# A change to a kernel

A Trainium2 kernel in raw Bass. Each change is traced through the code before it is run; then its result is given, and at the end why.

## The inputs

From the reference program:

~~~python
D_MODEL = 1024
BATCH = 1
SEQ = 512
DEPTH = 2
MEM_LEN = 256
D_FF = ((8 * D_MODEL // 3 + 255) // 256) * 256
D_MIX = D_MODEL
W_A = 3 * D_MIX // 8
W_B = 3 * D_MIX // 8
W_C = D_MIX - W_A - W_B
RG_BLOCK = 64
RG_HEADS = W_A // RG_BLOCK
RG_CONV_K = 4
RG_C = 8.0
GLA_HEADS = 4
GLA_DV = W_B // GLA_HEADS
GLA_DK = GLA_DV // 2
GLA_RANK = 16
GLA_TAU = 16.0
GLA_CHUNK = 64
CONV_K = 31
CONV_GROUPS = 4
XA_HEADS = 4
XA_HEAD_DIM = D_MODEL // XA_HEADS
ALPHA = (2.0 * DEPTH) ** 0.25
BETA = (8.0 * DEPTH) ** -0.25
EPS = 1e-5
SPLIT_SIZES = (W_A, W_A, GLA_HEADS * GLA_DK, GLA_HEADS * GLA_DK, W_B, W_B, GLA_RANK, 2 * W_C)
N_IN_COLS = 2 * W_A + 2 * GLA_HEADS * GLA_DK + 2 * W_B + GLA_RANK + 2 * W_C
kernel_name = "hybrid_rglru_gla_conformer_deepnorm"
~~~

The reference program's inputs, by name, type and shape:

~~~text
x: float32 [1, 512, 1024]
mem: float32 [1, 256, 1024]
ffn1_w_in: float32 [2, 1024, 5632]
ffn1_w_out: float32 [2, 2816, 1024]
ln1_g: float32 [2, 1024]
ln1_b: float32 [2, 1024]
mix_w_in: float32 [2, 1024, 2448]
rg_conv_w: float32 [2, 4, 384]
rg_conv_b: float32 [2, 384]
rg_w_r: float32 [2, 6, 64, 64]
rg_b_r: float32 [2, 384]
rg_w_i: float32 [2, 6, 64, 64]
rg_b_i: float32 [2, 384]
rg_lambda: float32 [2, 384]
gla_w_gate: float32 [2, 16, 192]
gla_b_gate: float32 [2, 192]
gla_norm_g: float32 [2, 96]
cv_dw_w: float32 [2, 31, 256]
cv_dw_b: float32 [2, 256]
cv_gn_g: float32 [2, 256]
cv_gn_b: float32 [2, 256]
mix_w_out: float32 [2, 1024, 1024]
ln2_g: float32 [2, 1024]
ln2_b: float32 [2, 1024]
xa_w_q: float32 [2, 1024, 1024]
xa_w_kv: float32 [2, 1024, 2048]
xa_w_o: float32 [2, 1024, 1024]
ln3_g: float32 [2, 1024]
ln3_b: float32 [2, 1024]
ffn2_w_in: float32 [2, 1024, 5632]
ffn2_w_out: float32 [2, 2816, 1024]
ln4_g: float32 [2, 1024]
ln4_b: float32 [2, 1024]
~~~

## The kernel

This version passes the check below. Parts that the changes do not touch are left out, as marked.

~~~python
import concourse.bass as bass
from concourse import mybir
from contextlib import ExitStack
F32 = mybir.dt.float32
F32R = mybir.dt.float32r
U32 = mybir.dt.uint32
ALU = mybir.AluOpType
ACT = mybir.ActivationFunctionType
AX = mybir.AxisListType
LAYERS = 2
SEQ = 512
D = 1024
MEM = 256
D_FF = 2816
P = 128
KT = D // P
FT = D_FF // P
TT = SEQ // P
ALPHA = (2.0 * LAYERS) ** 0.25
EPS = 1e-5
W_A, W_B, W_C = 384, 384, 256
AT, CT = W_A // P, W_C // P
RG_K, CONV_K = 4, 31
HEADS, DK, DV, RANK, CHUNK = 4, 48, 96, 16, 64
NCHUNK = SEQ // CHUNK
LR_ROW = DV
MIXK = AT + HEADS + CT
# ... lines 28 to 30 left out
RAW, SPLIT = 4, 2
S_IN = (0, 120)
S_OUT = (44, 164)
S_MIX, S_MIXOUT, S_KV, S_Q, S_AO = 60, 80, 88, 104, 112
SLOTS = 180
# ... lines 36 to 58 left out
NC_ = 1153
# ... lines 60 to 72 left out
def hybrid_decoder(nc, x_in, mem_in, consts_in, vecs_in, mats_in, w_in1, w_out1, w_in2, w_out2,
                   w_mix, w_v, w_mixout, w_kv, w_q, w_o, out):
    ctx = ExitStack()
    with ctx:
        def sb(name, shape, dt=F32):
            return ctx.enter_context(nc.sbuf_tensor(name, shape, dt))
        def sem(name):
            return ctx.enter_context(nc.semaphore(name))
        x = sb("x", [P, KT, SEQ])
        act_hi = sb("act_hi", [P, MIXK, SEQ], F32R)
# ... lines 83 to 86 left out
        work = sb("work", [P, 4, SEQ])
        consts = sb("consts", [P, NC_])
        vecs = sb("vecs", [P, NV])
        mats = sb("mats", [P, 1024])
        small = sb("small", [P, 48])
# ... lines 92 to 94 left out
        with ExitStack() as part:
            h_hi = part.enter_context(nc.sbuf_tensor("h_hi", [P, FT, SEQ], F32R))
            h_lo = part.enter_context(nc.sbuf_tensor("h_lo", [P, FT, SEQ], F32R))
        with ExitStack() as part:
            tmp = part.enter_context(nc.sbuf_tensor("tmp", [P, 2 * FT * SEQ], F32))
        with ExitStack() as part:
# ... lines 101 to 104 left out
            with ExitStack() as inner:
                mem_raw = inner.enter_context(nc.sbuf_tensor("mem_raw", [P, KT, MEM], F32))
                mem_hi = inner.enter_context(nc.sbuf_tensor("mem_hi", [P, KT, MEM], F32R))
                mem_lo = inner.enter_context(nc.sbuf_tensor("mem_lo", [P, KT, MEM], F32R))
# ... lines 109 to 118 left out
        psum = ctx.enter_context(nc.psum_tensor("psum", [P, 8, SEQ], F32))
# ... lines 120 to 125 left out
        average = consts[:, C_AVG:C_AVG + 1]
        zsum, zsqsum = work[:, 0, :], work[:, 1, :]
        def zsq(m):
            return work[:, 2 + m % 2, :]
# ... lines 130 to 147 left out
        v_tok = tmp[:, 32 * SEQ:35 * SEQ].rearrange("p (t e) -> p t e", t=TT)
        k_tok = tmp[:, 35 * SEQ:37 * SEQ].rearrange("p (t e) -> p t e", t=TT)
# ... lines 150 to 156 left out
        RS = [tile(13), tile(14)]
        def mixed_tile(k):
            kind, i = MIX_ORDER[k]
            t = {"r": XC, "c": CC, "h": OO}[kind][i]
# ... lines 161 to 167 stand in the diff
        slot_split = sem("slot_split")
        slot_multiplied = sem("slot_multiplied")
        eps_set = sem("eps_set")
        x_hi_made = sem("x_hi_made")
        x_split = sem("x_split")
        gate_silu = sem("gate_silu")
        h_made = sem("h_made")
        h_split = sem("h_split")
        z_added = sem("z_added")
        z_squared = sem("z_squared")
        z_summed = sem("z_summed")
        stats_ready = sem("stats_ready")
# ... lines 180 to 182 left out
        ident_made = sem("ident_made")
# ... lines 184 to 187 left out
        lam_log, lam_q, lam_tanh, lam_ready = (sem("lam_log"), sem("lam_q"), sem("lam_tanh"),
# ... lines 189 to 209 left out
        mixed_hi, mixed_split = sem("mixed_hi"), sem("mixed_split")
# ... lines 211 to 219 left out
        ctx_ready, ctx_hi_made, ctx_split = sem("ctx_ready"), sem("ctx_hi_made"), sem("ctx_split")
        out_stored = sem("out_stored")
        pool_wait_carrier, dve_wait_carrier = sem("pool_wait_carrier"), sem("dve_wait_carrier")
        def bank(b, rows=P, cols=SEQ):
            return psum[0:rows, b, 0:cols]
# ... lines 225 to 232 stand in the diff
                sp.dma_start(raw[:, j, 0:width], src).then_inc(raw_loaded[j], 16)
            def stage(dram, layer, s0, n, width):
                with sp.Fori(0, n // RAW) as it:
                    for j in range(RAW):
                        load(dram, layer, it * RAW + (s0 + j), it * RAW + j, j, n, width)
            with sp.Fori(0, LAYERS) as layer:
                stage(w_in1, layer, S_IN[0], 44, 8 * P)
                stage(w_out1, layer, S_OUT[0], 16, 11 * P)
                for s in range(20):
                    if V_SLOT <= s < V_SLOT + 2:
                        load(w_v, layer, S_MIX + s, s - V_SLOT, s % RAW, 2, 12 * P)
                    else:
                        i = s if s < V_SLOT else s - 2
                        load(w_mix, layer, S_MIX + s, i, s % RAW, 18, 8 * P)
                for s in range(8):
                    if s == RAW:
                        sp.wait_ge(mixed_split, layer * MIXK + MIXK)
                        sp.dma_start(mem_raw[:, :, :], mem_in).then_inc(mem_loaded, 16)
                    load(w_mixout, layer, S_MIXOUT + s, s, s % RAW, 8, MIXK * P)
                stage(w_kv, layer, S_KV, 16, 8 * P)
                stage(w_q, layer, S_Q, 8, 8 * P)
                stage(w_o, layer, S_AO, 8, 8 * P)
                stage(w_in2, layer, S_IN[1], 44, 8 * P)
                stage(w_out2, layer, S_OUT[1], 16, 11 * P)
            for part in range(4):
                sp.wait_ge(x_hi_made, KT + LAYERS * 4 * KT - KT + 2 * (part + 1))
                sp.dma_start(out[:, 2 * part:2 * part + 2, :],
                             x[:, 2 * part:2 * part + 2, :]).then_inc(out_stored, 16)
            sp.wait_ge(out_stored, 64)
        @block.gpsimd
        def _(pool):
            pool.sem_inc(slot_split, RAW)
            def split(layer, s, j, width):
                pool.wait_ge(w_hi_made, layer * (SLOTS - 2) + s - 1)
                r = j % SPLIT
                nc.gpsimd.tensor_tensor(w_lo[:, r, 0:width], raw[:, j, 0:width],
                                        w_hi[:, r, 0:width].bitcast(F32),
                                        ALU.subtract).then_inc(slot_split, 1)
            def split_first(layer, s):
                pool.wait_ge(raw_loaded[s], (layer * (SLOTS // RAW) + 1) * 16)
                pool.wait_ge(slot_multiplied, layer * SLOTS + s + 1)
                pool.sem_inc(pool_wait_carrier, 1)
# ... lines 275 to 277 left out
                nc.gpsimd.tensor_tensor(w_lo[:, s, 0:KT * P], src,
                                        w_hi[:, s, 0:KT * P].bitcast(F32),
                                        ALU.subtract).then_inc(slot_split, 1)
# ... lines 281 to 284 left out
            def split_x(layer, c):
                for k in range(KT):
                    pool.wait_ge(x_hi_made, layer * 4 * KT + c * KT + k + 1)
                    nc.gpsimd.tensor_tensor(act_lo[:, k, :], x[:, k, :],
                                            act_hi[:, k, :].bitcast(F32),
                                            ALU.subtract).then_inc(x_split, 1)
            def ffn(layer, f, c):
                s0 = S_IN[f]
                for j in range(RAW):
                    if j == SPLIT:
                        split_x(layer, c)
                    if f == 0 and j < SPLIT:
                        split_first(layer, j)
                    else:
                        split(layer, s0 + j, j, slot_width(s0))
                rest(layer, s0, 44, 1)
                rest(layer, S_OUT[f], 16, 0)
            with pool.Fori(0, LAYERS) as layer:
                ffn(layer, 0, 0)
                for s in range(20):
                    if s == SPLIT:
                        split_x(layer, 1)
                    split(layer, S_MIX + s, s % RAW, slot_width(S_MIX + s))
                for s in range(8):
                    if s == SPLIT:
                        for k in range(MIXK):
                            pool.wait_ge(mixed_hi, layer * MIXK + k + 1)
                            rows = mixed_rows(k)
                            nc.gpsimd.tensor_tensor(act_lo[0:rows, k, :], mixed_tile(k),
                                                    act_hi[0:rows, k, :].bitcast(F32),
                                                    ALU.subtract).then_inc(mixed_split, 1)
                    split(layer, S_MIXOUT + s, s % RAW, slot_width(S_MIXOUT))
                for s in range(8):
                    if s == 6:
                        split_x(layer, 2)
                    split(layer, S_KV + s, s % RAW, slot_width(S_KV))
                rest(layer, S_KV, 16, 2)
                rest(layer, S_Q, 8, 0)
                rest(layer, S_AO, 8, 0)
                ffn(layer, 1, 3)
# ... lines 325 to 332 stand in the diff
                return nc.tensor.matmul(o, a_lo, b_hi, start=False, stop=stop)
            def weight(r, u, rows=P):
                return (w_hi[0:rows, r, u * P:(u + 1) * P], w_lo[0:rows, r, u * P:(u + 1) * P])
            def act(k, rows=P):
# ... lines 337 to 367 stand in the diff
                        for part in range(2):
                            c = 8 * part + TT * a + t
                            last = nc.tensor.matmul(psum[:, 4 + a, t * P:(t + 1) * P],
                                                    small_split[:, c:c + 1].to_broadcast([P, P]),
                                                    ident_r[:, :], start=part == 0,
                                                    stop=part == 1)
                last.then_inc(bcast_ready, 1)
            def ffn(layer, f, c, n):
                base = layer * (2 * FT) + f * FT
                def pair(i, j, p0, first):
                    s = p0
# ... lines 379 to 416 stand in the diff
                    n = [t[0:2] for t in MIX_TILES].index((kind, i))
                    _, _, by_act, by_dve = MIX_TILES[n]
                    if by_act:
                        pe.wait_ge(evac, E + by_act)
# ... lines 421 to 429 stand in the diff
                for i in range(2):
                    project("ca", i)
                pe.wait_ge(vectors_loaded, layer * 32 + 32)
                for t in range(AT):
                    pe.wait_ge(xc_ready, layer * AT + t + 1)
                    for g in range(2):
# ... lines 436 to 438 left out
                        nc.tensor.matmul(bank(4 + n % 4), mats[:, (AT * g + t) * P:][:, 0:P],
# ... lines 440 to 444 left out
                for g in range(2):
                    last = nc.tensor.matmul(bank(6 + g),
# ... lines 447 to 451 left out
                for s in range(2):
                    slot_ready(layer, S_MIX + V_SLOT + s)
                    r = (V_SLOT + s) % SPLIT
                    for u in range(4):
                        k = 4 * s + u
                        for t in range(TT):
                            cols = slice(t * P, (t + 1) * P)
                            last = passes(bank(4 + t, P, W_B),
# ... lines 460 to 463 left out
                    last.then_inc(slot_multiplied, 1)
# ... lines 465 to 514 left out
                def group_norm(t, source, ready, signal):
# ... lines 516 to 518 left out
                    nc.tensor.matmul(bank(GN_BANK[t]), block64, source[t],
                                     start=True, stop=True).then_inc(signal, 1)
                def rms(h):
# ... lines 522 to 526 left out
                    nc.tensor.matmul(bank(4 + h % 2, DV), ones96, OSQ[h][0:DV, :],
# ... lines 528 to 541 left out
                output(3)
                rms(0)
                rms(1)
                pe.wait_ge(gn_root, layer * CT + 2)
                project("ya", 2)
# ... lines 547 to 552 stand in the diff
                pe.wait_ge(mem_split, layer + 1)
                def k_tile(m):
                    if m < 2:
# ... lines 556 to 564 stand in the diff
                k_tile(2)
                bcast(layer, 1)
                for m in range(3, KT):
                    k_tile(m)
                for half in range(2):
                    pe.wait_ge(kv_read, layer * 12 + 8 + 2 * half)
                    for s in range(4):
                        slot_ready(layer, S_KV + 8 + 4 * half + s)
                        for u in range(2):
                            k = 2 * s + u
                            for m in range(2):
                                last = passes(bank(2 + m), mem_hi[:, k, m * P:(m + 1) * P],
                                              mem_lo[:, k, m * P:(m + 1) * P],
                                              w_hi[:, s % SPLIT, u * SEQ:(u + 1) * SEQ],
                                              w_lo[:, s % SPLIT, u * SEQ:(u + 1) * SEQ],
                                              k == 0, k == KT - 1)
                        last.then_inc(slot_multiplied, 1)
# ... lines 582 to 589 stand in the diff
                    if h >= 1:
                        pe.wait_ge(exp_ready, layer * XH + h)
                    for t in range(TT):
                        o = psum[:, 2 + t // 2, t % 2 * MEM:(t % 2 + 1) * MEM]
                        cols = slice(t * P, (t + 1) * P)
                        for u in range(2):
                            k = 2 * h + u
                            last = passes(o, q_hi[:, k, cols], q_lo[:, k, cols],
                                          kT_hi[:, k, :], kT_lo[:, k, :], u == 0, u == 1)
                    last.then_inc(qk_ready, 1)
                def turn(h):
# ... lines 601 to 603 left out
                    for t in range(TT):
                        for m in range(2):
                            last = nc.tensor.transpose(psum[:, 4 + m, t * P:(t + 1) * P],
                                                       probs[:, h % 2, t, m * P:(m + 1) * P], ident)
                    last.then_inc(pT_ready, 1)
                def context(h):
                    pe.wait_ge(pT_split, layer * XH + h + 1)
                    for e in range(2):
                        if h >= 1:
                            pe.wait_ge(ctx_split, layer * KT + 2 * h - 1 + e)
                        cols = slice((2 * h + e) * P, (2 * h + e + 1) * P)
                        for m in range(2):
                            last = passes(bank(6 + e), v_hi[:, m, cols], v_lo[:, m, cols],
# ... lines 617 to 627 left out
                        q_tile(2 * h + 4)
                scores(XH - 1)
                context(XH - 2)
                def context_arrived(k):
                    if k == 2:
# ... lines 633 to 642 stand in the diff
            with pe.Fori(0, LAYERS) as layer:
                ffn(layer, 0, 0, 0)
                mixer(layer)
                attention(layer)
                ffn(layer, 1, 3, 3)
        @block.scalar
        def _(act):
            act.sem_inc(gate_silu, 2)
# ... lines 651 to 663 stand in the diff
                    act.wait_ge(raw_loaded[place], (layer * (SLOTS // RAW) + rnd + 1) * 16)
                    A(w_hi[:, place % SPLIT, 0:width], raw[:, place, 0:width],
                      ACT.Copy).then_inc(w_hi_made, 1)
# ... lines 667 to 673 stand in the diff
                        if last:
                            step(layer, s0 + it * RAW + j)
                        else:
# ... lines 677 to 683 stand in the diff
                body(n // RAW - 1, adv(n // RAW - 1, True))
            def squares(layer, n, s0, per_tile, between=None):
                A(small[:, 46:47], small[:, 47:48], ACT.Sqrt)
                def body(it, adv):
                    for j in range(RAW // per_tile):
                        for r in range(per_tile):
                            adv(j * per_tile + r)
                        m = it * (RAW // per_tile) + j
                        z = layer * 4 * KT + m + n * KT
                        act.wait_ge(z_added, z + (2 + 1))
                        act.wait_ge(z_summed, z + 1)
                        A(zsq(j), x[:, bass.ds(m, 1), :].rearrange("p a s -> p (a s)"),
                          ACT.Square).then_inc(z_squared, 1)
                rounds(layer, s0, KT * per_tile, body, between)
            def root(layer, n):
                act.wait_ge(var_ready, layer * 4 + n + 1)
                A(small[:, 16:20], small[:, 12:16], ACT.Sqrt).then_inc(std_ready, 1)
                if n >= 2:
                    A(small[:, 46:47], small[:, 47:48], ACT.Silu)
            def affine(layer, n, k):
                act.wait_ge(y_centered, layer * 4 * KT + n * KT + k + 1)
                c = V_LN + 16 * n + k
                A(x[:, k, :], x[:, k, :], ACT.Identity, bias=vec(c + 8), scale=vec(c))
                act.drain()
# ... lines 708 to 735 stand in the diff
                    step(layer, S_MIX + MIX_SLOT[kind, i])
                    return bank([t[0:2] for t in MIX_TILES].index((kind, i)) % 4)
                def l(n):
                    return lam[:, n * AT:(n + 1) * AT]
                for t in range(AT):
                    A(xa_pad[:, t, RG_K - 1:], read("xa", t), ACT.Copy).then_inc(evac, 1)
                for t in range(CT):
                    A(CC[t], read("cg", t), ACT.Sigmoid).then_inc(evac, 1)
                for t in range(CT):
                    step(layer, S_MIX + MIX_SLOT["ca", t])
                for t in range(AT):
                    for g, (dst, c) in enumerate(((RR, V_BR), (II, V_BI))):
                        n = 2 * t + g
                        act.wait_ge(rg_gate_ready, layer * 6 + n + 1)
                        A(dst[t], bank(4 + n % 4), ACT.Sigmoid, bias=vec(c + t)).then_inc(
# ... lines 751 to 753 left out
                for t in range(AT):
                    A(TH[t], RR[t], ACT.Tanh, scale=l(11)[:, t:t + 1])
                A(KK[0], read("k", 0), ACT.Copy).then_inc(evac, 1)
                for t in range(AT):
                    A(EE[t], RR[t], ACT.Exp, scale=l(12)[:, t:t + 1])
                act.drain()
                A(KK[1], read("k", 1), ACT.Copy).then_inc(evac, 1)
                for t in range(AT):
                    A(RR[t], TH[t], ACT.Sqrt).then_inc(rg_factors, 1)
                A(QQ[0], read("q", 0), ACT.Copy).then_inc(evac, 1)
# ... lines 764 to 766 left out
                A(QQ[1], read("q", 1), ACT.Copy).then_inc(evac, 1)
# ... lines 768 to 776 left out
                for g in range(2):
                    A(CU[g], CU[g], ACT.Ln, bias=1.0).then_inc(gla_log, 1)
                A(GG[1][0:DV, :], read("g", 1)[0:DV, :], ACT.Silu).then_inc(evac, 1)
                for g in range(2):
# ... lines 781 to 783 left out
                    A(GP[g], GP[g], ACT.Exp, scale=1 / 16).then_inc(gla_exp, 1)
                for s in range(2):
                    step(layer, S_MIX + V_SLOT + s)
                for t in range(TT):
                    A(v_tok[:, t, :], bank(4 + t, P, W_B), ACT.Copy).then_inc(evac, 1)
# ... lines 789 to 792 left out
                A(k_tok[:, 2:4, :].rearrange("p t e -> p (t e)"), bank(7), ACT.Copy).then_inc(
# ... lines 794 to 797 left out
                def read_o(h):
                    act.wait_ge(o_ready, layer * HEADS + h + 1)
                    A(OO[h][0:DV, :], bank(6 + h % 2, DV), ACT.Copy)
                    A(OSQ[h][0:DV, :], bank(6 + h % 2, DV), ACT.Square).then_inc(o_read, 1)
                def rms_sqrt(h):
# ... lines 803 to 805 left out
                    A(RS[h % 2][0:DV, :], bank(4 + h % 2, DV), ACT.Sqrt,
                      bias=small[0:DV, 47:48]).then_inc(rms_root, 1)
                def hi(k):
# ... lines 809 to 813 left out
                    A(act_hi[0:mixed_rows(k), k, :], mixed_tile(k), ACT.Copy).then_inc(mixed_hi, 1)
# ... lines 815 to 822 left out
                for t in range(CT):
                    act.wait_ge(gn_var, layer * CT + t + 1)
                    A(SQ[t], bank(GN_BANK[t]), ACT.Sqrt, bias=small[:, 47:48]).then_inc(gn_root, 1)
# ... lines 826 to 840 left out
                def split_mem():
                    act.wait_ge(mem_loaded, layer * 16 + 16)
                    A(mem_hi[:, :, :], mem_raw[:, :, :], ACT.Copy).then_inc(mem_hi_made, 1)
                squares(layer, 1, S_MIXOUT, 1, split_mem)
            def attention(layer):
                def read_k(m):
                    step(layer, S_KV + m)
                    A(k_st[:, m, :], bank(2 + m % 2, P, MEM), ACT.Copy).then_inc(kv_read, 1)
# ... lines 849 to 857 left out
                for half in range(2):
                    for s in range(4):
                        step(layer, S_KV + 8 + 4 * half + s)
                    for m in range(2):
                        A(v_st[:, m, half * SEQ:(half + 1) * SEQ], bank(2 + m),
                          ACT.Copy).then_inc(kv_read, 1)
                act.wait_ge(kv_split, layer * 2 + 2)
                def q_tile(m):
                    step(layer, S_Q + m)
                    A(q_hi[:, m, :], bank(m % 2), ACT.Copy).then_inc(q_hi_made, 1)
                def exps(h):
# ... lines 869 to 871 left out
                    for t in range(TT):
                        last = A(probs[:, h % 2, t, :],
                                 psum[:, 2 + t // 2, t % 2 * MEM:(t % 2 + 1) * MEM],
                                 ACT.Exp, scale=XSCALE,
                                 bias=small[:, 24 + h % 2 * 4 + t:25 + h % 2 * 4 + t],
                                 accum_out=small[:, 32 + h % 2 * 4 + t:33 + h % 2 * 4 + t])
                    last.then_inc(exp_ready, 1)
                def turned(h):
# ... lines 880 to 882 left out
                    A(pT_hi[:, :, :], psum[:, 4:6, :], ACT.Copy).then_inc(pT_hi_made, 1)
                def context(h):
                    for e in range(2):
                        act.wait_ge(ctx_ready, layer * KT + 2 * h + e + 1)
                        A(q_hi[:, 2 * h + e, :], bank(6 + e), ACT.Copy).then_inc(ctx_hi_made, 1)
# ... lines 888 to 901 left out
                squares(layer, 2, S_AO, 1)
                root(layer, 2)
                for k in range(KT):
                    affine(layer, 2, k)
            with act.Fori(0, LAYERS) as layer:
                act.drain()
                act.dma_start(vecs[:, :], vecs_in[bass.ds(layer, 1)].rearrange(
# ... lines 909 to 916 stand in the diff
                ffn(layer, 1, 3)
        @block.vector
        def _(dve):
            V = nc.vector
            dve.sem_inc(h_made, 2)
            dve.sem_inc(z_added, 2)
            dve.sem_inc(z_summed, 2)
# ... lines 924 to 930 stand in the diff
                dve.wait_ge(slot_multiplied, layer * SLOTS + s + (SPLIT + 1))
            def xt(it, j):
                return x[:, bass.ds(it * 2 + j, 1), :].rearrange("p a s -> p (a s)")
# ... lines 934 to 945 stand in the diff
                        V.tensor_tensor(zsqsum, zsqsum, zsq(j), ALU.add).then_inc(z_summed, 1)
                if between:
# ... lines 948 to 965 stand in the diff
                dve.wait_ge(std_ready, layer * 4 + n + 1)
                V.reciprocal(small[:, 8:12], small[:, 16:20])
                dve.drain()
                V.tensor_tensor(small[:, 8:12], small[:, 8:12], small[:, 12:16], ALU.mult)
                dve.drain()
                V.tensor_tensor(small[:, 8:12], small[:, 8:12], small[:, 16:20], ALU.add)
                dve.drain()
                V.reciprocal(small[:, 16:20], small[:, 8:12])
                dve.drain()
                V.tensor_tensor(small[:, 20:24], small[:, 0:4], small[:, 16:20], ALU.mult)
                dve.drain()
                V.tensor_scalar(small_split[:, 0:8], small[:, 16:24], 2.0, None, ALU.mult)
                dve.drain()
                V.scalar_tensor_tensor(small_split[:, 8:16], small[:, 16:24], 2.0,
                                       small_split[:, 0:8].bitcast(F32), ALU.mult,
                                       ALU.subtract).then_inc(scalars_split, 1)
                dve.wait_ge(bcast_ready, layer * 4 + n + 1)
                for k in range(KT):
                    V.tensor_tensor(x[:, k, :], x[:, k, :], bank(4), ALU.mult)
                    dve.drain()
                    V.tensor_tensor(x[:, k, :], x[:, k, :], bank(5),
                                    ALU.subtract).then_inc(y_centered, 1)
            def ffn(layer, f, n):
                base = layer * (2 * FT) + f * FT
                with dve.Fori(0, FT // 2) as it:
                    for j in range(2):
                        i = it * 2 + j
                        h = work[:, 2 + j, :]
                        hi = h_hi[:, bass.ds(i, 1), :].rearrange("p a s -> p (a s)")
                        lo = h_lo[:, bass.ds(i, 1), :].rearrange("p a s -> p (a s)")
                        done(layer, it * 4 + (S_IN[f] + 2 * j + 1))
                        dve.wait_ge(gate_silu, base + i + (2 + 1))
                        V.tensor_tensor(h, work[:, j, :], bank(2 * j + 1),
                                        ALU.mult).then_inc(h_made, 1)
                        dve.drain()
# ... lines 1001 to 1006 stand in the diff
                def l(n):
                    return lam[:, n * AT:(n + 1) * AT]
                dve.wait_ge(lam_log, layer + 1)
                V.tensor_scalar(l(4), l(1), 2.0, None, ALU.add)
                dve.drain()
                V.reciprocal(l(5), l(4))
                dve.drain()
                V.tensor_tensor(l(6), l(1), l(5), ALU.mult)
                V.tensor_scalar(l(10), vecs[:, V_LAM:V_LAM + AT], -1.0, 0.0, ALU.mult, ALU.max)
                dve.wait_ge(lam_tanh, layer + 1)
                V.tensor_tensor(l(7), l(3), l(3), ALU.mult)
                dve.drain()
                V.tensor_tensor(l(8), l(6), l(3), ALU.subtract)
                V.tensor_scalar(l(7), l(7), -1.0, 1.0, ALU.mult, ALU.add)
                dve.drain()
                V.reciprocal(l(9), l(7))
                dve.drain()
                V.tensor_tensor(l(9), l(9), l(8), ALU.mult)
                dve.drain()
                V.scalar_tensor_tensor(l(9), l(9), 2.0, l(2), ALU.mult, ALU.add)
                dve.drain()
                V.tensor_tensor(l(9), l(9), l(10), ALU.add)
                dve.drain()
                V.tensor_scalar(l(11), l(9), 4.0, None, ALU.mult)
                V.tensor_scalar(l(12), l(9), -8.0, None, ALU.mult).then_inc(lam_ready, 1)
            def mixer(layer):
                E = layer * EVACS
                dve.wait_ge(vectors_loaded, layer * 32 + 32)
# ... lines 1035 to 1078 left out
                for g in range(2):
# ... lines 1080 to 1085 left out
                    V.tensor_tensor(GP[g].rearrange("p (n c) -> p n c", c=CHUNK),
                                    c[:, :, CHUNK - 1:CHUNK].to_broadcast([P, NCHUNK, CHUNK]), c,
                                    ALU.subtract).then_inc(gla_cum, 1)
# ... lines 1089 to 1096 left out
                for n in range(NCHUNK - 1):
                    dve.drain()
                    dve.wait_ge(u_ready, layer * (NCHUNK - 1) + n + 1)
                    for g in range(2):
                        for r in range(2):
                            rows = slice(r * CHUNK, (r + 1) * CHUNK)
# ... lines 1103 to 1112 left out
                def mask(h):
# ... lines 1114 to 1116 left out
                    dve.sem_inc(dve_wait_carrier, 1)
# ... lines 1118 to 1134 left out
                for t in range(CT):
                    dve.wait_ge(gn_mean, layer * CT + t + 1)
                    V.tensor_tensor(CC[t], CC[t], bank(GN_BANK[t]), ALU.subtract).then_inc(
# ... lines 1138 to 1152 left out
                def split_mem():
                    dve.wait_ge(mem_hi_made, layer + 1)
                    V.tensor_tensor(mem_lo[:, :, :], mem_raw[:, :, :],
                                    mem_hi[:, :, :].bitcast(F32),
                                    ALU.subtract).then_inc(mem_split, 1)
                residual(layer, 1, S_MIXOUT, 1, ALPHA, split_mem)
            def attention(layer):
                norm(layer, 1, EPS)
                for n, (st, hi, lo) in enumerate(((k_st, kT_hi, kT_lo), (v_st, v_hi, v_lo))):
# ... lines 1162 to 1164 left out
                    V.tensor_tensor(lo[:, :, :], st[:, :, :], hi[:, :, :].bitcast(F32),
                                    ALU.subtract).then_inc(kv_split, 1)
                def q_tile(m):
                    dve.wait_ge(q_hi_made, layer * KT + m + 1)
                    V.tensor_tensor(q_lo[:, m, :], bank(m % 2), q_hi[:, m, :].bitcast(F32),
                                    ALU.subtract).then_inc(q_split, 1)
                def softmax(h):
# ... lines 1172 to 1182 left out
                    for t in range(TT):
                        last = V.tensor_scalar(probs[:, h % 2, t, :], probs[:, h % 2, t, :],
                                               small[:, c + t:c + t + 1], None, ALU.mult)
                    last.then_inc(probs_ready, 1)
                def turned(h):
                    dve.wait_ge(pT_hi_made, layer * XH + h + 1)
                    V.tensor_tensor(pT_lo[:, :, :], psum[:, 4:6, :], pT_hi[:, :, :].bitcast(F32),
                                    ALU.subtract).then_inc(pT_split, 1)
                def context(h):
                    for e in range(2):
                        dve.wait_ge(ctx_hi_made, layer * KT + 2 * h + e + 1)
                        V.tensor_tensor(q_lo[:, 2 * h + e, :], bank(6 + e),
                                        q_hi[:, 2 * h + e, :].bitcast(F32),
                                        ALU.subtract).then_inc(ctx_split, 1)
# ... lines 1197 to 1206 left out
                softmax(XH - 1)
                context(XH - 2)
                turned(XH - 1)
                context(XH - 1)
# ... lines 1211 to 1218 stand in the diff
                ffn(layer, 1, 3)
def kernel(**inputs):
    import numpy as np
    import concourse.bacc as bacc
# ... lines 1223 to 1226 left out
    def tiles(w, kt=KT):
        n = w.shape[2] // P
        return np.ascontiguousarray(
            w.reshape(L, kt, P, n, P).transpose(0, 3, 2, 1, 4)).reshape(L * n, P, kt * P)
    def ffn_in(w):
        w = w.reshape(L, KT, P, 2, FT, P).transpose(0, 4, 3, 2, 1, 5)
        return np.ascontiguousarray(w).reshape(L * 2 * FT, P, KT * P)
    def ffn_out(w):
        w = w.reshape(L, 2, FT // 2, P, KT, P).transpose(0, 4, 1, 3, 2, 5)
        return np.ascontiguousarray(w).reshape(L * 2 * KT, P, FT // 2 * P)
# ... lines 1237 to 1256 left out
    for n, (kind, i) in enumerate(MIX_ORDER):
        rows, at = {"r": (P, i * P), "h": (DV, W_A + i * DV), "c": (P, W_A + W_B + i * P)}[kind]
# ... lines 1259 to 1287 left out
    consts = np.zeros((P, NC_), f32)
# ... lines 1289 to 1315 left out
~~~

## The check

Each version is built for the chip and then run in the instruction-level simulator with its race detector on. The run must end, and the outputs must be finite and agree with the reference within bounds. A version can fail by a data race, a semaphore race, a deadlock, NaN or inf, wrong values, a read of memory that it has not written, or a refusal by the build. The simulator fills memory that was never written with NaN and refuses most reads of bytes that still belong to an earlier tile.

## Change 1, to the kernel above

~~~diff
--- before.py
+++ after.py
@@ -161,7 +161,8 @@
             return t[0:DV, :] if kind == "h" else t
         def mixed_rows(k):
             return DV if MIX_ORDER[k][0] == "h" else P
-        consts_loaded, x_loaded = sem("consts_loaded"), sem("x_loaded")
+        consts_loaded = sem("consts_loaded")
+        x_loaded = [sem(f"x_loaded{part}") for part in range(4)]
         vectors_loaded, mem_loaded = sem("vectors_loaded"), sem("mem_loaded")
         raw_loaded = [sem(f"raw_loaded{j}") for j in range(RAW)]
         w_hi_made = sem("w_hi_made")
@@ -225,8 +226,6 @@
         block = ctx.enter_context(nc.Block())
         @block.sync
         def _(sp):
-            sp.dma_start(consts[:, :], consts_in).then_inc(consts_loaded, 16)
-            sp.dma_start(x[:, :, :], x_in).then_inc(x_loaded, 16)
             def load(dram, layer, s, i, j, per_layer, width):
                 sp.wait_ge(slot_split, layer * SLOTS + s + 1)
                 src = dram[bass.ds(layer * per_layer + i, 1)].rearrange("a p n -> (a p) n")
@@ -325,8 +324,6 @@
         @block.tensor
         def _(pe):
             pe.sem_inc(slot_multiplied, SPLIT)
-            pe.wait_ge(consts_loaded, 16)
-            pe.wait_ge(ident_made, 1)
             def passes(o, a_hi, a_lo, b_hi, b_lo, start, stop):
                 nc.tensor.matmul(o, a_hi, b_hi, start=start, stop=False)
                 nc.tensor.matmul(o, a_hi, b_lo, start=False, stop=False)
@@ -337,31 +334,56 @@
                 return act_hi[0:rows, k, :], act_lo[0:rows, k, :]
             def slot_ready(layer, s):
                 pe.wait_ge(slot_split, layer * SLOTS + s + (RAW + 1))
-            def tile_of(o, r, operand, n):
+            def tile_of(layer, s, o, r, operand, n, start=True, stop=True, rows=lambda k: P):
+                pe.wait_ge(w_hi_made, layer * (SLOTS - 2) + s - 1)
                 for k in range(n):
-                    last = passes(o, *weight(r, k), *operand(k), k == 0, k == n - 1)
+                    hi = weight(r, k, rows(k))[0]
+                    b_hi, b_lo = operand(k, rows(k))
+                    nc.tensor.matmul(o, hi, b_hi, start=start and k == 0, stop=False)
+                    nc.tensor.matmul(o, hi, b_lo, start=False, stop=False)
+                slot_ready(layer, s)
+                for k in range(n):
+                    last = nc.tensor.matmul(o, weight(r, k, rows(k))[1], operand(k, rows(k))[0],
+                                            start=False, stop=stop and k == n - 1)
                 last.then_inc(slot_multiplied, 1)
-            def first_pair(layer, s, n, rows, arrived, act=act):
+            def first_pair(layer, s, n, rows, hi_arrived, lo_arrived, act=act):
                 slot_ready(layer, s)
                 slot_ready(layer, s + 1)
                 for k in range(n):
-                    arrived(k)
+                    hi_arrived(k)
+                    b_hi, b_lo = act(k, rows(k))
                     for j in range(2):
-                        last = passes(bank(j), *weight(j, k, rows(k)), *act(k, rows(k)),
-                                      k == 0, k == n - 1)
+                        for part in range(2):
+                            nc.tensor.matmul(bank(j), weight(j, k, rows(k))[part], b_hi,
+                                             start=k == 0 and part == 0, stop=False)
+                    lo_arrived(k)
+                    for j in range(2):
+                        last = nc.tensor.matmul(bank(j), weight(j, k, rows(k))[0], b_lo,
+                                                start=False, stop=k == n - 1)
                         if k == n - 1:
                             last.then_inc(slot_multiplied, 1)
             def x_arrived(layer, c):
-                return lambda k: pe.wait_ge(x_split, layer * 4 * KT + c * KT + k + 1)
+                return (lambda k: pe.wait_ge(x_hi_made, layer * 4 * KT + c * KT + k + 1),
+                        lambda k: pe.wait_ge(x_split, layer * 4 * KT + c * KT + k + 1))
             def stats(layer, n):
-                pe.wait_ge(z_summed, layer * 4 * KT + (n + 1) * KT + 2)
-                for a in range(2):
+                done = layer * 4 * KT + (n + 1) * KT
+                pe.wait_ge(consts_loaded, 16)
+                def total(a, source, before):
                     for t in range(TT):
                         last = nc.tensor.matmul(psum[:, 6, a * TT + t:a * TT + t + 1],
-                                                work[:, a, t * P:(t + 1) * P], average,
-                                                start=True, stop=True)
-                last.then_inc(stats_ready, 1)
+                                                source[:, t * P:(t + 1) * P], average,
+                                                start=before and a == 0 and t == 0,
+                                                stop=not before and a == 1 and t == TT - 1)
+                    return last
+                pe.wait_ge(z_summed, done + 1)
+                total(0, zsum, True)
+                total(1, zsqsum, True)
+                pe.wait_ge(z_added, done + 2)
+                total(0, x[:, KT - 1, :], False)
+                pe.wait_ge(z_squared, done)
+                total(1, zsq(KT - 1), False).then_inc(stats_ready, 1)
             def bcast(layer, n):
+                pe.wait_ge(ident_made, 1)
                 pe.wait_ge(scalars_split, layer * 4 + n + 1)
                 for a in range(2):
                     for t in range(TT):
@@ -379,38 +401,31 @@
                     pe.wait_ge(gate_silu, base + i + 1)
                     pe.wait_ge(h_made, base + i + 1)
                     if first:
-                        first_pair(layer, s, KT, lambda k: P, x_arrived(layer, c))
+                        first_pair(layer, s, KT, lambda k: P, *x_arrived(layer, c))
                         return
                     for g in range(2):
-                        slot_ready(layer, s + g)
-                        tile_of(bank(2 * j + g), g, act, KT)
+                        tile_of(layer, s + g, bank(2 * j + g), g, act, KT)
                 pair(0, 0, S_IN[f], True)
                 pair(1, 1, S_IN[f] + 2, False)
                 with pe.Fori(1, FT // 2) as it:
                     for j in range(2):
                         pair(it * 2 + j, j, it * 4 + (S_IN[f] + 2 * j), False)
                 with pe.Fori(0, KT // 2) as it:
-                    pe.wait_ge(h_split, base + FT)
                     for j in range(2):
                         pe.wait_ge(z_added, layer * 4 * KT + it * 2 + (n * KT + j + 1))
                         for r in range(2):
-                            slot_ready(layer, it * 4 + (S_OUT[f] + 2 * j + r))
-                            for u in range(11):
-                                k = 11 * r + u
-                                last = passes(bank(j), *weight(r, u), h_hi[:, k, :], h_lo[:, k, :],
-                                              k == 0, k == FT - 1)
-                            last.then_inc(slot_multiplied, 1)
+                            pe.wait_ge(h_split, base + (r + 1) * FT // 2)
+                            tile_of(layer, it * 4 + (S_OUT[f] + 2 * j + r), bank(j), r,
+                                    lambda u, rows: (h_hi[:, FT // 2 * r + u, :],
+                                                     h_lo[:, FT // 2 * r + u, :]),
+                                    FT // 2, r == 0, r == 1)
                 stats(layer, n)
                 bcast(layer, n)
             def out_rest(layer, s0, n, units, rows, act):
                 with pe.Fori(1, KT // 2) as it:
                     for j in range(2):
                         pe.wait_ge(z_added, layer * 4 * KT + it * 2 + (n * KT + j + 1))
-                        slot_ready(layer, it * 2 + (s0 + j))
-                        for k in range(units):
-                            last = passes(bank(j), *weight(j, k, rows(k)), *act(k, rows(k)),
-                                          k == 0, k == units - 1)
-                        last.then_inc(slot_multiplied, 1)
+                        tile_of(layer, it * 2 + (s0 + j), bank(j), j, act, units, rows=rows)
             def mixer(layer):
                 E = layer * EVACS
                 def project(kind, i):
@@ -421,9 +436,8 @@
                     if by_dve:
                         pe.wait_ge(ca_used, layer * CT + by_dve)
                     s = S_MIX + MIX_SLOT[kind, i]
-                    slot_ready(layer, s)
-                    tile_of(bank(n % 4), s % SPLIT, act, KT)
-                first_pair(layer, S_MIX, KT, lambda k: P, x_arrived(layer, 1))
+                    tile_of(layer, s, bank(n % 4), s % SPLIT, act, KT)
+                first_pair(layer, S_MIX, KT, lambda k: P, *x_arrived(layer, 1))
                 project("xa", 2)
                 for i in range(2):
                     project("cg", i)
@@ -547,6 +561,7 @@
                 rms(2)
                 rms(3)
                 first_pair(layer, S_MIXOUT, MIXK, mixed_rows,
+                           lambda k: pe.wait_ge(mixed_hi, layer * MIXK + k + 1),
                            lambda k: pe.wait_ge(mixed_split, layer * MIXK + k + 1))
                 out_rest(layer, S_MIXOUT, 1, MIXK, mixed_rows, act)
             def attention(layer):
@@ -556,9 +571,8 @@
                         pe.wait_ge(gn_root, layer * CT + m + 1)
                     else:
                         pe.wait_ge(kv_read, layer * 12 + m - 1)
-                    slot_ready(layer, S_KV + m)
-                    tile_of(bank(2 + m % 2, P, MEM), m % SPLIT,
-                            lambda k: (mem_hi[:, k, :], mem_lo[:, k, :]), KT)
+                    tile_of(layer, S_KV + m, bank(2 + m % 2, P, MEM), m % SPLIT,
+                            lambda k, rows: (mem_hi[:, k, :], mem_lo[:, k, :]), KT)
                 k_tile(0)
                 k_tile(1)
                 stats(layer, 1)
@@ -582,8 +596,7 @@
                 pe.wait_ge(x_split, layer * 4 * KT + 3 * KT)
                 def q_tile(m):
                     pe.wait_ge(q_split, layer * KT + m + 1)
-                    slot_ready(layer, S_Q + m)
-                    tile_of(bank(m % 2), m % SPLIT, act, KT)
+                    tile_of(layer, S_Q + m, bank(m % 2), m % SPLIT, act, KT)
                 def scores(h):
                     pe.wait_ge(kv_split, layer * 2 + 2)
                     pe.wait_ge(q_split, layer * KT + 2 * h + 2 + 2)
@@ -633,10 +646,11 @@
                         turn(XH - 1)
                     if k == 2 * (XH - 1):
                         context(XH - 1)
-                    pe.wait_ge(ctx_split, layer * KT + k + 1)
+                    pe.wait_ge(ctx_hi_made, layer * KT + k + 1)
                 def ctx_operand(k, rows=P):
                     return q_hi[0:rows, k, :], q_lo[0:rows, k, :]
-                first_pair(layer, S_AO, KT, lambda k: P, context_arrived, ctx_operand)
+                first_pair(layer, S_AO, KT, lambda k: P, context_arrived,
+                           lambda k: pe.wait_ge(ctx_split, layer * KT + k + 1), ctx_operand)
                 out_rest(layer, S_AO, 2, KT, lambda k: P, ctx_operand)
                 stats(layer, 2)
                 bcast(layer, 2)
@@ -651,13 +665,17 @@
             A = nc.scalar.activation
             def vec(c, rows=P):
                 return vecs[0:rows, c:c + 1]
+            for part in range(4):
+                act.dma_start(x[:, 2 * part:2 * part + 2, :],
+                              x_in[:, 2 * part:2 * part + 2, :]).then_inc(x_loaded[part], 16)
+            act.dma_start(consts[:, :], consts_in).then_inc(consts_loaded, 16)
             act.wait_ge(eps_set, 1)
             A(small[:, 46:47], small[:, 47:48], ACT.Silu)
+            for k in range(KT):
+                act.wait_ge(x_loaded[k // 2], 16)
+                A(act_hi[:, k, :], x[:, k, :], ACT.Copy).then_inc(x_hi_made, 1)
             act.wait_ge(consts_loaded, 16)
             A(ident_r[:, :], ident, ACT.Copy).then_inc(ident_made, 1)
-            act.wait_ge(x_loaded, 16)
-            for k in range(KT):
-                A(act_hi[:, k, :], x[:, k, :], ACT.Copy).then_inc(x_hi_made, 1)
             def advance(layer, s, place, rnd, width):
                 act.wait_ge(slot_multiplied, layer * SLOTS + s + (SPLIT + 1))
                 if width:
@@ -667,7 +685,7 @@
             def step(layer, s):
                 n = s + SPLIT
                 advance(layer, s, n % RAW, n // RAW, slot_width(n) if n < SLOTS else 0)
-            def rounds(layer, s0, n, body, between=None):
+            def rounds(layer, s0, n, body, between=None, first=None):
                 def adv(it, last):
                     def f(j):
                         m = j + SPLIT
@@ -677,7 +695,9 @@
                             advance(layer, it * RAW + (s0 + j), m % RAW,
                                     it + (s0 // RAW + m // RAW), slot_width(s0))
                     return f
-                with act.Fori(0, n // RAW - 1) as it:
+                if first:
+                    body(0, adv(0, True), first)
+                with act.Fori(1 if first else 0, n // RAW - 1) as it:
                     body(it, adv(it, False))
                 if between:
                     between()
@@ -708,28 +728,33 @@
                 A(act_hi[:, k, :], x[:, k, :], ACT.Copy).then_inc(x_hi_made, 1)
             def ffn(layer, f, n):
                 base = layer * (2 * FT) + f * FT
-                def body(it, adv):
+                def body(it, adv, first=None):
                     for j in range(2):
                         adv(2 * j)
                         act.wait_ge(h_made, base + it * 2 + (j + 1))
                         A(work[:, j, :], bank(2 * j), ACT.Silu).then_inc(gate_silu, 1)
                         adv(2 * j + 1)
-                rounds(layer, S_IN[f], 2 * FT, body)
+                        if first:
+                            first(layer, j)
+                rounds(layer, S_IN[f], 2 * FT, body, first=decay_rates if f == 0 else None)
                 squares(layer, n, S_OUT[f], 2)
                 root(layer, n)
                 for k in range(KT):
                     affine(layer, n, k)
-            def decay_rates(layer):
+            def decay_rates(layer, part):
                 lm = vecs[:, V_LAM:V_LAM + AT]
                 def l(n):
                     return lam[:, n * AT:(n + 1) * AT]
-                A(l(0), lm, ACT.Abs)
-                act.drain()
-                A(l(1), l(0), ACT.Exp, scale=-1.0)
-                act.drain()
-                A(l(2), l(1), ACT.Ln, bias=1.0).then_inc(lam_log, 1)
-                act.drain()
-                A(l(3), l(2), ACT.Tanh, scale=0.5).then_inc(lam_tanh, 1)
+                if part == 0:
+                    act.wait_ge(vectors_loaded, layer * 32 + 32)
+                    A(l(0), lm, ACT.Abs)
+                    act.drain()
+                    A(l(1), l(0), ACT.Exp, scale=-1.0)
+                    act.drain()
+                    A(l(2), l(1), ACT.Ln, bias=1.0).then_inc(lam_log, 1)
+                else:
+                    act.drain()
+                    A(l(3), l(2), ACT.Tanh, scale=0.5).then_inc(lam_tanh, 1)
                 A(small[:, 46:47], small[:, 47:48], ACT.Silu)
             def mixer(layer):
                 def read(kind, i):
@@ -909,8 +934,6 @@
                     "a p n -> (a p) n")).then_inc(vectors_loaded, 16)
                 act.dma_start(mats[:, :], mats_in[bass.ds(layer, 1)].rearrange(
                     "a p n -> (a p) n")).then_inc(vectors_loaded, 16)
-                act.wait_ge(vectors_loaded, layer * 32 + 32)
-                decay_rates(layer)
                 ffn(layer, 0, 0)
                 mixer(layer)
                 attention(layer)
@@ -924,7 +947,8 @@
             dve.sem_inc(q_split, 2)
             V.memset(small[:, 47:48], EPS).then_inc(eps_set, 1)
             dve.wait_ge(consts_loaded, 16)
-            dve.wait_ge(x_loaded, 16)
+            for part in range(4):
+                dve.wait_ge(x_loaded[part], 16)
             def vec(c, rows=P):
                 return vecs[0:rows, c:c + 1]
             def done(layer, s):
@@ -934,12 +958,15 @@
             def residual(layer, n, s0, per_tile, alpha, between=None):
                 dve.drain()
                 V.memset(work[:, 0:2, :], 0.0)
-                def tiles(it):
+                def tiles(it, last=False):
                     for j in range(2):
                         z = layer * 4 * KT + it * 2 + (n * KT + j)
                         done(layer, it * (2 * per_tile) + (s0 + (j + 1) * per_tile - 1))
                         V.scalar_tensor_tensor(xt(it, j), xt(it, j), alpha, bank(j), ALU.mult,
                                                ALU.add).then_inc(z_added, 1)
+                        if last and j == 1:
+                            dve.sem_inc(z_summed, 1)
+                            return
                         dve.drain()
                         V.tensor_tensor(zsum, zsum, xt(it, j), ALU.add)
                         dve.wait_ge(z_squared, z + 1)
@@ -948,18 +975,16 @@
                     with dve.Fori(0, KT // 4) as it:
                         tiles(it)
                     between()
-                    with dve.Fori(KT // 4, KT // 2) as it:
-                        tiles(it)
-                else:
-                    with dve.Fori(0, KT // 2) as it:
-                        tiles(it)
+                with dve.Fori(KT // 4 if between else 0, KT // 2 - 1) as it:
+                    tiles(it)
+                tiles(KT // 2 - 1, True)
             def norm(layer, n, eps):
                 dve.wait_ge(stats_ready, layer * 4 + n + 1)
-                V.tensor_copy(small[:, 0:8], psum[:, 6, 0:8])
+                V.tensor_copy(small[:, 0:4], psum[:, 6, 0:4])
                 dve.drain()
                 V.tensor_tensor(small[:, 8:12], small[:, 0:4], small[:, 0:4], ALU.mult)
                 dve.drain()
-                V.tensor_tensor(small[:, 8:12], small[:, 4:8], small[:, 8:12], ALU.subtract)
+                V.tensor_tensor(small[:, 8:12], psum[:, 6, 4:8], small[:, 8:12], ALU.subtract)
                 dve.drain()
                 V.tensor_scalar(small[:, 12:16], small[:, 8:12], 0.0, eps, ALU.max,
                                 ALU.add).then_inc(var_ready, 1)
@@ -1001,6 +1026,8 @@
                         V.tensor_copy(hi, h)
                         dve.drain()
                         V.tensor_tensor(lo, h, hi.bitcast(F32), ALU.subtract).then_inc(h_split, 1)
+                if f == 0:
+                    decay_rates(layer)
                 residual(layer, n, S_OUT[f], 2, 2 * ALPHA)
                 norm(layer, n, 4 * EPS)
             def decay_rates(layer):
@@ -1211,8 +1238,6 @@
                 residual(layer, 2, S_AO, 1, ALPHA)
                 norm(layer, 2, EPS)
             with dve.Fori(0, LAYERS) as layer:
-                dve.wait_ge(vectors_loaded, layer * 32 + 32)
-                decay_rates(layer)
                 ffn(layer, 0, 0)
                 mixer(layer)
                 attention(layer)
~~~

### Trace

1. The hunks, in order.
- `x_loaded` becomes four semaphores.
- The SP loads of `consts` and `x` go, and so do PE's opening waits.
- `tile_of` runs its hi products after `w_hi_made` and its lo products after `slot_ready`.
- `first_pair` takes separate hi and lo arrivals.
- `stats` accumulates in bank 6 and takes tile 7 straight from `x` and `zsq`.
- The FFN output waits `h_split` by half.
- `out_rest`, `project`, `k_tile` and `q_tile` use the new `tile_of`. The mixed and context first pairs get new waits.
- ACT issues the `x` and `consts` DMAs, peels round 0 and splits `decay_rates` into two parts.
- DVE waits for four `x` parts, peels the last residual pair with `dve.sem_inc(z_summed, 1)`, reads `psum[:, 6, 4:8]` directly, and moves its `decay_rates`.

2. Loads. Each `x_loaded[part]` gets one DMA of 16 and is waited for at 16. ACT copies `x[:, k, :]` after `x_loaded[k // 2]`, Pool reads `x` after `x_hi_made`, and DVE waits for all four. PE's first printed reads of constants are `average`, after `consts_loaded` in `stats`, and `ident_r`, after `ident_made` in `bcast`. Later uses follow in PE order. This closes.

3. Does `w_hi_made` name the right slot in `tile_of`? Slots 0 and 1 of each layer come from `split_first`, so slot 2 is ACT's first, and `s - 1` = 1. Slot 44 needs 43. In layer 1, slot 2 needs 178 + 1 = 179. ACT refills that half only after `slot_multiplied`, which now rides on the last lo product, so neither `w_hi` nor `w_lo` is replaced early. Every lambda passed as `operand` takes two arguments. This closes.

4. FFN output, now started earlier. `base + (r + 1) * FT // 2` is base+11, then base+22, and the reads are `h` tiles 0..10, then 11..21. The old wait for base+22 also protected the PSUM banks. Can m=0 overwrite bank 0 while tile i=20 is unread? `gate_silu >= base+22` before pair 21 proves only tiles through 19. Slot 44's weight, however, comes from ACT's advance for s=42, issued after the `Silu` of `bank(0)` for i=20. The Trainium skill (tensor engine) gives ScalarE a strict FIFO queue, so `w_hi_made` for slot 44 comes after that read. Bank 1 is first written for m=1, after m=0, r=1 has waited base+22, so DVE's read for i=20 is finished. The hazard closes.

5. `first_pair`. Bank j starts once, at k=0 and part 0. Hi/hi and lo/hi follow, then hi/lo after `lo_arrived`. For x the hi count is `layer*32 + c*8 + k + 1`: eight initial copies, then eight per norm. Context reads `q_hi` after `ctx_hi_made` and `q_lo` after `ctx_split`. `scores(XH-1)` has waited for `q_split` 2+8, so banks 0 and 1 are free. Mixed tiles pair `mixed_hi` with `mixed_split`, while both slots still need `slot_ready`. Nothing wrong appears in the printed lines.

6. ACT's peel and decay rates. For f=0 the rounds are 0, then 1..9, then 10. `adv(0, True)` calls `step(layer, j)`, which gives the same place and round as the loop form. Part 0 waits for `vectors_loaded`. Part 1 drains before reading `l(2)`. DVE waits for `lam_log` and `lam_tanh`, both of which ACT reaches in round 0 because `h_made` starts at 2. No cycle.

7. Arithmetic of `stats`. The first matmul has `start=True` at column 0. The Trainium skill (PSUM) says that this clears the bits of the whole bank over the written quadrants, and here M=128 covers all four. Columns 1..7 then find clear bits and overwrite; the second totals add. `zsum` holds tiles 0..6 and `x[:, 7, :]` is added. `zsqsum` likewise gets `zsq(7)`, which is `work[:, 3, :]`. The split subtraction has one PSUM operand. Values are right provided the reads are ordered.

8. Are those reads ordered? Take layer 0, n=0, so done=8. `z_summed` starts at 2, and tiles 0..5 bring it to 8. Tile 6 issues `V.tensor_tensor(zsqsum, zsqsum, zsq(j), ALU.add).then_inc(z_summed, 1)`, which should make 9. PE waits `z_summed >= done + 1` = 9 and then reads `zsum` and `zsqsum`. Tile 7 waits for its slot, issues the `scalar_tensor_tensor`, and then runs `dve.sem_inc(z_summed, 1)`.

9. Can that last increment be the one that makes 9? No drain stands between tile 6's `zsqsum` add and the `sem_inc`; the `return` skips the `dve.drain()` that follows in the other tiles. The Trainium skill (PSUM) puts sequencer semaphore operations in a separate class from engine instructions: the sequencer waits only for prior instructions to be dispatched, so such an increment is no completion signal. With tile 6's add in flight the semaphore stands at 8, `sem_inc` makes 9, and PE may start on `zsum` and `zsqsum`.

10. Does another wait order it? `done(...)` for tile 7 waits on `slot_multiplied`. PE's tile 7 waits for `z_added` at n*KT+8, which with the initial 2 means tiles 0..5 were added; it carries nothing about tile 6's sums. ACT's square of tile 7 needs `z_summed >= 8`, also tiles 0..5. PE's later `z_added >= done + 2` comes after `total(0, zsum, True)` and `total(1, zsqsum, True)`. So two increments can meet the wait at 9, and one of them does not order the data.

11. How likely is the bad schedule? Tile 7's matmuls usually end well after tile 6's add, so a run will probably give good numbers. The pattern recurs in all four norms of both layers. Whether the detector orders a queue's `sem_inc` after the completion of earlier engine instructions is not shown; the kernel's other mid-stream uses are wait carriers, whose value no printed line waits for.

12. The remaining waits balance: the eighth count brings `z_summed` to done+2, so the next norm's base stays right. PE reads `x[7]` after `z_added` 10 and `zsq(7)` after `z_squared` 8.

13. Weighing. Data flow, slot counts, banks and flags close, and the riskiest bank access closes on slot 44's `w_hi_made`. One ordering stays open: `z_summed` at done+1 can be met by the bare `sem_inc` instead of tile 6's completed add. It is a possible rather than a certain failure, and would be reported on the semaphore before values drift. The forecast is a semaphore race, with a substantial chance of passing if the check treats the increment as ordered in its queue.

Verdict before the run: it fails with a semaphore race (chance of passing: 45 in 100).

### Result

The version failed with a semaphore race.

~~~text
SemaphoreRace: DVE (I-6550) increments semaphore 122:z_summed from 9 to 10 and is not ordered after PE (I-2068)'s wait for it >= 9, which can be met by DVE (I-6545) (incremented it to 9) and also by this update: on hardware the wait may pass after either.
~~~

## Trying a fix

Step 9 found it. I-6550, the bare `dve.sem_inc(z_summed, 1)`, is not ordered after tile 6's counted increment I-6545, nor after PE's wait I-2068 for 9. The repair attaches it to the first `norm` instruction, behind `stats_ready`, which puts it after PE's wait.

~~~diff
--- before.py
+++ after.py
@@ -966,5 +966,4 @@
                                                ALU.add).then_inc(z_added, 1)
                         if last and j == 1:
-                            dve.sem_inc(z_summed, 1)
                             return
                         dve.drain()
@@ -981,5 +980,5 @@
             def norm(layer, n, eps):
                 dve.wait_ge(stats_ready, layer * 4 + n + 1)
-                V.tensor_copy(small[:, 0:4], psum[:, 6, 0:4])
+                V.tensor_copy(small[:, 0:4], psum[:, 6, 0:4]).then_inc(z_summed, 1)
                 dve.drain()
                 V.tensor_tensor(small[:, 8:12], small[:, 0:4], small[:, 0:4], ALU.mult)
~~~

PE can now meet its wait only with tile 6's completed add, and the eighth increment follows `stats_ready`, which PE raises after that wait. Each residual has one `norm`, so the count stays 8 per norm, and ACT's later waits still reach their values. No printed line needs done+2 before `norm`. The remaining risk is a second fault elsewhere in this large change, such as the bank 6 accumulation or a left-out wait. Chance of passing: 76 in 100.

The patched version passed the check.

The run confirms the patched version under the check; it was not run on a chip. The patch cures the fault: tile 6's add is the only increment that can bring 9, and the eighth follows `stats_ready`. PE's early start on the sums and the peeled last pair stay. No other hunk is proven alone.

## Why change 1 failed

The rule is that an increment outside a `wait_ge`'s count that could stand in for one the wait counted must be ordered after the wait, or after the increments that the wait counted. The message applies it: I-6550 can meet PE's wait for 9 as well as I-6545 can. The Trainium skill (PSUM) says that a sequencer's semaphore operation waits only for dispatch of earlier engine instructions, so a chip could let PE read sums without tile 6. Before the change, PE's wait for 10 needed all eight completions.

The trace in hindsight. Steps 8 to 10 decided it, and they hold: they count 9 for tile 6's add, find the bare `dve.sem_inc(z_summed, 1)` and show that no other wait covers tile 6's sums. Step 11 is a guess where it says tile 7's matmuls "usually end well after" the add; step 3 leans on left-out lines of `split_first`. The doubt left open in step 11, whether the check orders a queue's `sem_inc` after earlier engine instructions, is settled for this check: the message treats both increments as able to meet the wait. The patched version keeps the count that step 12 relies on.

To carry over. When a change replaces an increment attached to an engine instruction by a bare `sem_inc`, check each wait below the new total: if the bare increment could supply its last count, that wait no longer proves the earlier data complete.
